# A change to a kernel

A Trainium2 kernel in Tile for eight cores. Each change is traced through the code before it is run; then its result is given, and at the end why.

## The inputs

From the reference program:

~~~python
D_MODEL = 2048
BATCH = 1
SEQ = 256
DEPTH = 2
N_MIXERS = 2
EPS = 1e-6
CONV_WIDTH = 4
SSD_EXPAND = 2
SSD_D_INNER = SSD_EXPAND * D_MODEL
SSD_HEAD_DIM = 64
SSD_HEADS = SSD_D_INNER // SSD_HEAD_DIM
SSD_GROUPS = 8
SSD_HEADS_PER_GROUP = SSD_HEADS // SSD_GROUPS
SSD_D_STATE = 128
SSD_CHUNK = 128
SSD_BC_WIDTH = SSD_GROUPS * SSD_D_STATE
SSD_CONV_DIM = SSD_D_INNER + 2 * SSD_BC_WIDTH
SSD_PROJ = SSD_D_INNER + SSD_CONV_DIM + SSD_HEADS
ML_D_INNER = 2 * D_MODEL
ML_HEADS = 8
ML_V_DIM = ML_D_INNER // ML_HEADS
ML_QK_DIM = ML_V_DIM // 2
ML_QK_WIDTH = 2 * ML_HEADS * ML_QK_DIM
ML_CHUNK = 64
ML_PROJ = ML_QK_WIDTH + 3 * ML_D_INNER + 2 * ML_HEADS
N_SSD = (DEPTH + 1) // 2
N_ML = DEPTH // 2
kernel_name = "hybrid_ssd_mlstm_adaln_trunk"
F32 = jnp.float32
~~~

The reference program's inputs, by name, type and shape, before any split over the cores:

~~~text
x: bfloat16 [1, 256, 2048]
c: bfloat16 [1, 2048]
norm_w: bfloat16 [2, 2048]
ada_w: bfloat16 [2, 2048, 6144]
ada_b: bfloat16 [2, 6144]
ssd_w_in: bfloat16 [1, 2048, 10304]
ssd_conv_w: bfloat16 [1, 4, 6144]
ssd_conv_b: bfloat16 [1, 6144]
ssd_dt_bias: bfloat16 [1, 64]
ssd_a_log: bfloat16 [1, 64]
ssd_d: bfloat16 [1, 64]
ssd_norm_w: bfloat16 [1, 4096]
ssd_w_out: bfloat16 [1, 4096, 2048]
ml_w_in: bfloat16 [1, 2048, 16400]
ml_conv_w: bfloat16 [1, 4, 4096]
ml_conv_b: bfloat16 [1, 4096]
ml_igate_b: bfloat16 [1, 8]
ml_fgate_b: bfloat16 [1, 8]
ml_norm_w: bfloat16 [1, 4096]
ml_w_out: bfloat16 [1, 4096, 2048]
final_norm_w: bfloat16 [2048]
~~~

## The kernel

This version passes the check below.

~~~python
from concourse import mybir
import concourse.bass as bass
BF = mybir.dt.bfloat16
F32 = mybir.dt.float32
AF = mybir.ActivationFunctionType
ALU = mybir.AluOpType
AX = mybir.AxisListType
ALL = ("core_a", "core_b", "hbm")
GROUPS = [list(range(8))]
EPS = 1e-6
def input_shard_spec():
    return {
        "ssd_w_out": (None, ALL, None),
        "ml_w_out": (None, ALL, None),
        "ssd_norm_w": (None, ALL),
        "ml_norm_w": (None, ALL),
        "ssd_dt_bias": (None, ALL),
        "ssd_a_log": (None, ALL),
        "ssd_d": (None, ALL),
        "ml_igate_b": (None, ALL),
        "ml_fgate_b": (None, ALL),
    }
def kernel(tc, ins, outs):
    nc = tc.nc
    pe, act, dve, pool, sp = nc.tensor, nc.scalar, nc.vector, nc.gpsimd, nc.sync
    ds = bass.ds
    pid = nc.sync.partition_id()
    apid = nc.scalar.partition_id()
    gpid = nc.gpsimd.partition_id()
    vpid = nc.vector.partition_id()
    import contextlib
    stack = contextlib.ExitStack()
    with stack:
        cst = stack.enter_context(tc.sbuf_pool(name="cst", bufs=1))
        wp = stack.enter_context(tc.sbuf_pool(name="wp", bufs=12))
        psA = stack.enter_context(tc.psum_pool(name="psA", bufs=3))
        psM = stack.enter_context(tc.psum_pool(name="psM", bufs=2))
        psY = stack.enter_context(tc.psum_pool(name="psY", bufs=1))
        psS = stack.enter_context(tc.psum_pool(name="psS", bufs=2))
        def acc_t():
            return psA.tile([128, 4, 128], F32, name="acc")
        def mm_t():
            return psM.tile([128, 512], F32, name="mm")
        def sm_t():
            return psS.tile([128, 512], F32, name="sm")
        def wchunk():
            return wp.tile([128, 16, 256], BF, name="wch")
        def t_(shape, dt, name, tag=None):
            return cst.tile(shape, dt, name=name, tag=tag or name)
        def tt(out, a, b, op):
            return dve.tensor_tensor(out=out, in0=a, in1=b, op=op)
        def sts(out, a, s, op0, b, op1):
            return dve.scalar_tensor_tensor(out=out, in0=a, scalar=s, in1=b, op0=op0, op1=op1)
        ET = mybir.EngineType
        stack.enter_context(tc.manual_schedule(engines={ET.PE, ET.Activation, ET.DVE, ET.SP}))
        identf = t_([128, 128], F32, "identf")
        dve.memset(identf[:], 1.0)
        pool.affine_select(out=identf[:], in_=identf[:], compare_op=ALU.is_equal, fill=0.0, base=0,
                           pattern=[[-1, 128]], channel_multiplier=1)
        onesb = t_([128, 128], BF, "onesb")
        dve.memset(onesb[:], 1.0)
        onesf = t_([128, 128], F32, "onesf")
        dve.memset(onesf[:], 1.0)
        zeror = t_([1, 128], F32, "zeror")
        dve.memset(zeror[:], 0.0)
        tri = t_([128, 256], F32, "tri")
        dve.memset(tri[:], 1.0)
        pool.affine_select(out=tri[:], in_=tri[:], compare_op=ALU.is_ge, fill=0.0, base=0,
                           pattern=[[1, 256]], channel_multiplier=-1)
        negm = t_([128, 128], BF, "negm")
        dve.memset(negm[:], 0.0)
        pool.affine_select(out=negm[:], in_=negm[:], compare_op=ALU.is_ge, fill=-1e30, base=0,
                           pattern=[[1, 128]], channel_multiplier=-1)
        i3 = t_([72, 8], BF, "i3")
        dve.memset(i3[:], 0.0)
        nhalf = t_([128, 1], F32, "nhalf")
        dve.memset(nhalf[:], -0.5)
        xpre = t_([128, 6, 259], BF, "xpre", "xpre")
        dve.memset(xpre[:, :, 0:3], 0.0)
        a3 = t_([72, 256], BF, "a3")
        dve.memset(a3[:], 0.0)
        rows2 = t_([64, 128], BF, "rows2")
        dve.memset(rows2[:], 0.0)
        rowsE = t_([16, 128], BF, "rowsE")
        dve.memset(rowsE[:], 0.0)
        aWb = t_([128, 16, 40], BF, "aWb", "xdt")
        dve.memset(aWb[:], 0.0)
        ones8 = t_([8, 256], F32, "ones8", "xa")
        dve.memset(ones8[:], 1.0)
        rows = t_([128, 128], BF, "rows")
        dve.memset(rows[:], 0.0)
        crow = t_([16, 128], BF, "crow")
        act.dma_start(out=crow[:], in_=ins["c"].rearrange("b (k f) -> (b k) f", f=128))
        ab = ins["ada_b"].rearrange("l (s c) -> l s c", s=3)
        def ada_bias(l):
            act.dma_start(out=rowsE[0:6, :],
                          in_=ab[l, :, ds(apid * 256, 256)].rearrange("s (j f) -> s j f", f=128))
        ada_bias(0)
        act.dma_start(out=rowsE[6:10, :], in_=ins["norm_w"][:, ds(apid * 256, 256)].rearrange("l (j f) -> l j f", f=128))
        brow = t_([1, 536], BF, "brow")
        act.dma_start(out=brow[0:1, 0:8], in_=ins["ssd_dt_bias"][0:1, :])
        act.dma_start(out=brow[0:1, 8:16], in_=ins["ssd_a_log"][0:1, :])
        act.dma_start(out=brow[0:1, 16:24], in_=ins["ssd_d"][0:1, :])
        xt = [t_([128, 2048], BF, "xt%d" % h, "hT%d" % h) for h in range(2)]
        xv = ins["x"][0].rearrange("(t p) d -> p t d", p=128)
        sp.dma_start(out=xt[0][:], in_=xv[:, 0, :])
        ada = [ins["ada_w"][l].rearrange("(k p) c -> p k c", p=128) for l in range(2)]
        def load_ada(l, s, parts=4):
            w = wchunk()
            n = 16 // parts
            for h in range(parts):
                last = sp.dma_start(out=w[:, n * h:n * h + n, :],
                                    in_=ada[l][:, n * h:n * h + n, ds(pid * 256 + s * 2048, 256)])
            return w
        w_sc0 = load_ada(0, 1)
        w_sh0 = load_ada(0, 0)
        sp.dma_start(out=xt[1][:], in_=xv[:, 1, :])
        pool.dma_start(out=rows[16:32, :], in_=ins["ssd_conv_w"][0, :, ds(gpid * 512, 512)].rearrange("k (j f) -> k j f", f=128))
        cwb = ins["ssd_conv_w"][0, :, 4096:6144].rearrange("k (b c) -> b k c", b=2)
        pool.dma_start(out=rows[32:40, :], in_=cwb[:, :, ds(gpid * 128, 128)])
        pool.dma_start(out=rows[40:42, :], in_=ins["ssd_conv_b"][0, 4096:6144].rearrange("(b c) -> b c", b=2)[:, ds(gpid * 128, 128)])
        pool.dma_start(out=brow[0:1, 24:536], in_=ins["ssd_conv_b"][0:1, ds(gpid * 512, 512)])
        pool.dma_start(out=rows[42:46, :], in_=ins["ssd_norm_w"].rearrange("l (j f) -> (l j) f", f=128))
        xo = t_([32, 2048], BF, "xo", "eBB")
        for h in range(2):
            pool.dma_start(out=xo[16 * h:16 * h + 16, :], in_=ins["x"][0, ds(gpid * 16 + 128 * h, 16), :])
        def dep(inst, on, sync, reason):
            nm = lambda x: getattr(x, "ins", x)
            tc.add_manual_dep(nm(inst), nm(on).name, mybir.DependencyInfo(
                mybir.DependencyClass.Sync if sync else mybir.DependencyClass.NoSync, mybir.DependencyReason.DATA), reason=reason)
        Wi = ins["ssd_w_in"][0].rearrange("(k p) c -> p k c", p=128)
        Wm = ins["ml_w_in"][0].rearrange("(k p) c -> p k c", p=128)
        w_dt = t_([128, 16, 8], BF, "w_dt")
        sp.dma_start(out=w_dt[:], in_=Wi[:, :, ds(pid * 8 + 10240, 8)])
        def load_cols(W, off, stride):
            w = wchunk()
            for h in range(4):
                lds.append(sp.dma_start(out=w[:, 4 * h:4 * h + 4, :], in_=W[:, 4 * h:4 * h + 4, ds(pid * stride + off, 256)]))
            return w
        lds = []
        w_x = [load_cols(Wi, 4096 + 256 * i, 512) for i in range(2)]
        ident = t_([128, 128], BF, "ident")
        dve.tensor_copy(ident[:], identf[:])
        tiny = t_([1, 2], F32, "tiny")
        def preload(f):
            act.activation(tiny[0:1, 0:1], nhalf[0:1, 0:1], f)
        cs = t_([16, 128], F32, "cs")
        act.activation(cs[:], crow[:], AF.Silu)
        ps = sm_t()
        pe.matmul(ps[:, 0:16], cs[:], identf[0:16, 0:16], start=True, stop=True)
        c2 = t_([128, 16, 2], BF, "c2")
        dve.tensor_copy(c2[:, :, 0], ps[:, 0:16])
        tt(c2[:, :, 1], ps[:, 0:16], c2[:, :, 0], ALU.subtract)
        def gemv(ps, off, w):
            for j in range(2):
                for k in range(16):
                    o = 2 * (off + j)
                    pe.matmul(ps[:, o:o + 2], w[:, k, j * 128:(j + 1) * 128], c2[:, k, :], start=(k == 0), stop=(k == 15))
        def exchange(dst, src, stream, **kw):
            with tc.collective(replica_groups=GROUPS, shared_outs=[dst], sems=1, stream=stream) as cc:
                inc = cc.remote_dma_broadcast_einops(dst, src, remote_sem=cc.sems[0], **kw)
                cc.wait_inc(cc.sems[0], inc, acquire=[dst])
                return cc.last_trigger
        def fold2(out, ps, n, bias):
            v = ps[:, 0:2 * n].rearrange("p (c two) -> p c two", two=2)
            tt(out, v[:, :, 0], bias, ALU.add)
            tt(out, out, v[:, :, 1], ALU.add)
        powx = []
        ssx = t_([128, 2], F32, "ssx")
        rx = t_([128, 2], F32, "rx")
        xTr = t_([128, 16, 256], BF, "xTr", "s2")
        xnT = [[t_([128, 8, 128], F32, "xnT%d%d" % (h, i), "n%d%d" % (h, i)) for i in range(2)] for h in range(2)]
        rbs = [t_([128, 128], F32, "rb%d" % h) for h in range(2)]
        def colscale(out, col, n=128):
            dg = t_([128, 128], F32, "dg")
            dve.tensor_scalar(out=dg[0:n, 0:n], in0=identf[0:n, 0:n], scalar1=col, scalar2=None, op0=ALU.mult)
            pe.matmul(out, onesf[0:n, :], dg[0:n, 0:n], start=True, stop=True)
        def x_square(h):
            junk = t_([128, 2048], BF, "junk", ("eAA", "eAB")[h])
            act.activation(junk[:], xt[h][:], AF.Square, accum_out=ssx[:, h:h + 1])
        def x_rstd(h):
            dve.tensor_scalar(out=ssx[:, h:h + 1], in0=ssx[:, h:h + 1], scalar1=1.0 / 2048, scalar2=EPS, op0=ALU.mult, op1=ALU.add)
            powx.append(pool.tensor_tensor(out=rx[:, h:h + 1], in0=ssx[:, h:h + 1], in1=nhalf[:], op=ALU.pow))
        def x_bcast(h):
            ps = sm_t()
            colscale(ps[:, 0:128], rx[:, h:h + 1])
            dve.tensor_copy(rbs[h][:], ps[:, 0:128])
        def x_tr(h, kk, eng):
            ps = mm_t()
            for k2 in range(4):
                k = 4 * kk + k2
                pe.matmul(ps[:, 128 * k2:128 * k2 + 128], xt[h][:, k * 128:k * 128 + 128], ident[:], start=True, stop=True)
            v = ps[:].rearrange("p (a b) -> p a b", a=4)
            o = xTr[:, 4 * kk:4 * kk + 4, 128 * h:128 * h + 128]
            if eng is act:
                act.copy(o, v)
            else:
                dve.tensor_copy(o, v)
        def x_norm(h, kks=range(4)):
            for kk in kks:
                tt(xnT[h][kk // 2][:, 4 * (kk % 2):4 * (kk % 2) + 4, :], xTr[:, 4 * kk:4 * kk + 4, 128 * h:128 * h + 128],
                   rbs[h][:].unsqueeze(1).to_broadcast([128, 4, 128]), ALU.mult)
        x_square(0)
        x_tr(0, 0, dve)
        x_tr(0, 1, dve)
        x_rstd(0)
        x_tr(0, 2, act)
        x_tr(0, 3, act)
        m0 = t_([128, 4], F32, "m0")
        M0 = t_([128, 8, 4], F32, "M0")
        ps = sm_t()
        pe.matmul(ps[:, 0:16], rowsE[:], ident[0:16, 0:16], start=True, stop=True)
        prm = t_([128, 16], F32, "prm")
        dve.tensor_copy(prm[:], ps[:, 0:16])
        psm = sm_t()
        gemv(psm, 2, w_sc0)
        x_bcast(0)
        gemv(psm, 0, w_sh0)
        x_norm(0, [0, 1])
        fold2(m0[:], psm, 4, prm[:, 0:4])
        sts(m0[:, 2:4], m0[:, 2:4], 1.0, ALU.add, prm[:, 6:8], ALU.mult)
        trig0 = exchange(M0[:], m0[:], "m0", repeat="R p f -> S p R f")
        for p_ in powx:
            dep(trig0, p_, False, "token norms before the exchange")
        dep(lds[2], trig0, True, "loads behind the modulation exchange")
        x_square(1)
        x_rstd(1)
        x_norm(0, [2, 3])
        for b in range(3):
            dve.tensor_copy(i3[32 * b:32 * b + 8, :], ident[32 * b:32 * b + 8, 32 * b:32 * b + 8])
        sel8 = t_([8, 8, 16], BF, "sel8")
        dve.tensor_copy(sel8[:], ident[0:8, 0:8].unsqueeze(2).to_broadcast([8, 8, 16]))
        for kk in range(2):
            x_tr(1, kk, act)
        prsT = t_([128, 32], F32, "prs")
        prs = prsT[:]
        hb = t_([128, 8], F32, "hb")
        hcol = t_([8, 2], F32, "hcol")
        dgx = t_([128, 4, 4, 128], BF, "dgx", "dg_c")
        def prs_make():
            ps = sm_t()
            pe.matmul(ps[:, 0:32], rows[0:64, :], ident[0:64, 16:48], start=True, stop=True)
            pe.matmul(ps[:, 32:40], onesb[0:1, :], brow[0:1, 16:24], start=True, stop=True)
            for i in range(2):
                pe.matmul(ps[0:8, 40 + i:41 + i], brow[0:1, 8 * i:8 * i + 8], onesb[0:1, 0:1], start=True, stop=True)
            dve.tensor_copy(prsT[:], ps[:, 0:32])
            dve.tensor_copy(hb[:], ps[:, 32:40])
            dve.tensor_copy(hcol[:], ps[0:8, 40:42])
        def dg_build(js, eng):
            return [eng.tensor_scalar(out=dgx[:, j, k, :], in0=ident[:], scalar1=prs[:, 4 * k + j:4 * k + j + 1], scalar2=None, op0=ALU.mult)
                    for j in js for k in range(4)]
        prs_make()
        warm = psY.tile([128, 4, 128], F32, name="yps")
        def warm_up(n):
            for _ in range(n):
                pe.matmul(warm[:], ident[:], negm[:].unsqueeze(1).to_broadcast([128, 4, 128]), start=True, stop=True)
        warm_up(4)
        w_bc = wchunk()
        Wbc = Wi[:, :, 8192:10240].rearrange("p k (b c) -> p k b c", b=2)
        for hf in range(2):
            for b in range(2):
                sp.dma_start(out=w_bc[:, 8 * hf:8 * hf + 8, 128 * b:128 * b + 128], in_=Wbc[:, 8 * hf:8 * hf + 8, b, ds(pid * 128, 128)])
        w_z = [load_cols(Wi, 256 * i, 512) for i in range(2)]
        def load_wout(name):
            Wo = ins[name][0].rearrange("(k p) d -> p k d", p=128)
            res = []
            for i in range(2):
                w = wp.tile([128, 4, 1024], BF, name="wch")
                for h in range(4):
                    sp.dma_start(out=w[:, h, :], in_=Wo[:, h, 1024 * i:1024 * i + 1024])
                res.append(w)
            return res
        sp.dma_start(out=rows2[0:6, :], in_=ab[1, :, ds(pid * 256, 256)].rearrange("s (j f) -> s j f", f=128))
        for qk in range(2):
            sp.dma_start(out=rows2[6 + 8 * qk:14 + 8 * qk, :],
                           in_=ins["ml_conv_w"][0, :, ds(pid * 256 + 2048 * qk, 256)].rearrange("k (j f) -> k j f", f=128))
        mcb = ins["ml_conv_b"][0].rearrange("(q c) -> q c", q=2)
        sp.dma_start(out=rows2[22:26, :], in_=mcb[:, ds(pid * 256, 256)].rearrange("q (j f) -> q j f", f=128))
        sp.dma_start(out=rows2[26:30, :], in_=ins["ml_norm_w"].rearrange("l (j f) -> (l j) f", f=128))
        gbr = t_([1, 2], BF, "gbr")
        sp.dma_start(out=gbr[0:1, 0:1], in_=ins["ml_igate_b"][0:1, :])
        sp.dma_start(out=gbr[0:1, 1:2], in_=ins["ml_fgate_b"][0:1, :])
        w_o1 = load_wout("ssd_w_out")
        w_a1 = [load_ada(0, 2)] + [load_ada(1, s) for s in range(2)]
        iq = len(lds)
        w_q = load_cols(Wm, 0, 256)
        w_k = load_cols(Wm, 2048, 256)
        wgr = t_([128, 16, 16], BF, "wgr")
        sp.dma_start(out=wgr[:], in_=Wm[:, :, 16384:16400])
        w_v = [load_cols(Wm, 4096 + 256 * i, 512) for i in range(2)]
        w_og = [load_cols(Wm, 8192 + 256 * i, 512) for i in range(2)]
        w_mz = [load_cols(Wm, 12288 + 256 * i, 512) for i in range(2)]
        w_o2 = load_wout("ml_w_out")
        w_g1 = load_ada(1, 2)
        fnr = t_([8, 256], BF, "fnr")
        sp.dma_start(out=fnr[:], in_=ins["final_norm_w"].rearrange("(b f) -> b f", f=256))
        Acol = t_([8, 1], F32, "Acol")
        DI = t_([128, 8, 128], BF, "DI")
        def di_make():
            for h in range(8):
                dve.tensor_scalar(out=DI[:, h, :], in0=ident[:], scalar1=hb[:, h:h + 1], scalar2=None, op0=ALU.mult)
        xres = t_([128, 16, 32], BF, "xres")
        hT = [t_([128, 16, 128], BF, "hT_%d" % h, "hT%d" % h) for h in range(2)]
        def make_h(h, engs):
            for k in range(16):
                eng = engs[k % len(engs)]
                r, j = k // 2, k % 2
                o = hT[h][:, k, :]
                if eng is act:
                    act.activation(o, xnT[h][k // 8][:, k % 8, :], AF.Identity, scale=M0[:, r, 2 + j:3 + j], bias=M0[:, r, j:j + 1])
                else:
                    x_ = eng.tensor_scalar(out=o, in0=xnT[h][k // 8][:, k % 8, :], scalar1=M0[:, r, 2 + j:3 + j],
                                           scalar2=M0[:, r, j:j + 1], op0=ALU.mult, op1=ALU.add)
                    if eng is pool:
                        last = x_
            return last
        aW = t_([128, 16, 8], F32, "aW", "sqo")
        sh2 = t_([128, 16, 2], BF, "sh2")
        tt(aW[:].rearrange("p (r j) c -> p r j c", j=2), w_dt[:].rearrange("p (r j) c -> p r j c", j=2),
           M0[:, :, 2:4].unsqueeze(3).to_broadcast([128, 8, 2, 8]), ALU.mult)
        HE = [dve, act, dve, act, dve, dve, act, dve, pool, act, dve, pool, dve, act, dve, pool]
        ph = make_h(0, HE)
        for i_ in dg_build([0, 1, 2, 3], pool):
            dep(i_, ph, False, "h first")
        dve.tensor_copy(aWb[:, :, 0:8], aW[:])
        tt(aWb[:, :, 32:40], aW[:], aWb[:, :, 0:8], ALU.subtract)
        dve.tensor_copy(sh2[:, :, 0].rearrange("p (r j) -> p r j", j=2), M0[:, :, 0:2])
        tt(sh2[:, :, 1].rearrange("p (r j) -> p r j", j=2), M0[:, :, 0:2], sh2[:, :, 0].rearrange("p (r j) -> p r j", j=2), ALU.subtract)
        preload(AF.Softplus)
        def dt_mm():
            psd = sm_t()
            psc = sm_t()
            for k in range(16):
                pe.matmul(psd[0:40, 0:256], aWb[:, k, :], xTr[:, k, :], start=(k == 0), stop=(k == 15))
            for k in range(16):
                pe.matmul(psc[0:8, 0:2], w_dt[:, k, :], sh2[:, k, :], start=(k == 0), stop=(k == 15))
            return psd, psc
        dtc = t_([8, 1], F32, "dtc")
        dlo = t_([8, 256], F32, "dlo", "rsum")
        dtr = t_([8, 256], F32, "dtr", "cvb")
        avr = t_([8, 256], F32, "avr", "x1_0")
        acs = t_([8, 256], F32, "acs", "x1_1")
        dts = t_([128, 2, 8], F32, "dts")
        amid = t_([8, 256], BF, "amid")
        ares = t_([8, 2, 256], F32, "ares", "cvq")
        na3 = t_([72, 256], BF, "na3", "xb")
        def proj(w, h_of):
            ps = acc_t()
            for j in range(2):
                for k in range(16):
                    pe.matmul(ps[:, j, :], w[:, k, 128 * j:128 * j + 128], h_of(k), start=(k == 0), stop=(k == 15))
            return ps[:, 0:2, :]
        def h1(h):
            return lambda k: hT[h][:, k, :]
        bc = t_([128, 2, 256], BF, "bc")
        xs = t_([128, 2, 512], BF, "xs")
        xdt = t_([128, 2, 512], BF, "xdt")
        gTs = [t_([128, 4, 128], BF, "gT%d" % h) for h in range(2)]
        fbs = [t_([128, 128], F32, "fb%d" % h) for h in range(2)]
        Md = {}
        Ed = {}
        BLK = {"AA": (0, 0), "AB": (0, 1), "BB": (1, 1)}
        def dt_rest(psd, psc):
            act.copy(dlo[:], psd[32:40, 0:256])
            tt(dtc[:], psc[0:8, 0:1], hcol[:, 0:1], ALU.add)
            tt(dtc[:], psc[0:8, 1:2], dtc[:], ALU.add)
            tt(dlo[:], psd[0:8, 0:256], dlo[:], ALU.add)
            for t in range(2):
                tt(dlo[:, 128 * t:128 * t + 128], dlo[:, 128 * t:128 * t + 128], rbs[t][0:8, :], ALU.mult)
            act.activation(dtr[:], dlo[:], AF.Softplus, bias=dtc[:])
            act.activation(Acol[:], hcol[:, 1:2], AF.Exp)
        def av_make():
            dve.tensor_scalar(out=avr[:], in0=dtr[:], scalar1=Acol[:], scalar2=-1.0, op0=ALU.mult, op1=ALU.mult)
            dve.tensor_tensor_scan(out=acs[:], data0=ones8[:], data1=avr[:], initial=0.0, op0=ALU.mult, op1=ALU.add)
            dve.tensor_copy(a3[0:8, :], acs[:])
            tt(ares[:, 0, :], acs[:], a3[0:8, :], ALU.subtract)
            dve.tensor_copy(amid[:], ares[:, 0, :])
            dve.tensor_copy(a3[32:40, :], ares[:, 0, :])
            tt(ares[:, 1, :], ares[:, 0, :], amid[:], ALU.subtract)
            dve.tensor_copy(a3[64:72, :], ares[:, 1, :])
            dve.tensor_scalar(out=na3[:], in0=a3[:], scalar1=-1.0, scalar2=None, op0=ALU.mult)
        def dts_make():
            ps = sm_t()
            for t in range(2):
                pe.matmul(ps[:, 8 * t:8 * t + 8], dtr[:, 128 * t:128 * t + 128], identf[0:8, 0:8], start=True, stop=True)
            dve.tensor_copy(dts[:], ps[:, 0:16].rearrange("p (t h) -> p t h", t=2))
        def e_blk(nm):
            sb, tb = BLK[nm]
            E_ = t_([128, 8, 128], F32, "E" + nm, "e" + nm)
            for q in range(2):
                ps = mm_t()
                v = ps[:].rearrange("p (a b) -> p a b", a=4)
                pe.matmul(v, na3[:, 128 * sb:128 * sb + 128], i3[:, 4 * q:4 * q + 4].unsqueeze(2).to_broadcast([72, 4, 128]),
                          start=True, stop=False, skip_group_check=True)
                for i in range(4):
                    h = 4 * q + i
                    pe.matmul(v[:, i, :], i3[:, h:h + 1].to_broadcast([72, 128]), a3[:, 128 * tb:128 * tb + 128],
                              start=False, stop=(i == 3 and sb != tb), skip_group_check=True)
                if sb == tb:
                    pe.matmul(v, ident[:], negm[:].unsqueeze(1).to_broadcast([128, 4, 128]),
                              start=False, stop=True, skip_group_check=True)
                act.activation(E_[:, 4 * q:4 * q + 4, :], v, AF.Exp)
            Ed[nm] = E_
        def xres_make():
            ps = mm_t()
            for k in range(16):
                pe.matmul(ps[:, 32 * k:32 * k + 32], xo[:, 128 * k:128 * k + 128], ident[0:32, 0:32], start=True, stop=True)
            act.copy(xres[:].rearrange("p a b -> p (a b)"), ps[:])
        def rms_col(pcol, extra=None):
            col = t_([128, 1], F32, "rcol")
            if extra is None:
                dve.tensor_scalar(out=col[:], in0=pcol, scalar1=1.0 / 512, scalar2=EPS, op0=ALU.mult, op1=ALU.add)
            else:
                sts(col[:], pcol, 1.0 / 512, ALU.mult, extra, ALU.add)
            pool.tensor_tensor(out=col[:], in0=col[:], in1=nhalf[:], op=ALU.pow)
            return col
        def conv(out, src, t0, w, b):
            dve.tensor_scalar(out=out[0], in0=src[0][:, t0:t0 + 128], scalar1=w[0][0], scalar2=b[0], op0=ALU.mult, op1=ALU.add)
            dve.tensor_scalar(out=out[1], in0=src[1][:, t0:t0 + 128], scalar1=w[1][0], scalar2=b[1], op0=ALU.mult, op1=ALU.add)
            for k in range(1, 4):
                for i in range(2):
                    sts(out[i], src[i][:, t0 + k:t0 + k + 128], w[i][k], ALU.mult, out[i], ALU.add)
        def s_x(i, h):
            ps = proj(w_x[i], h1(h))
            act.copy(xpre[:, 2 * i:2 * i + 2, 3 + 128 * h:131 + 128 * h], ps)
        def s_xconv(h):
            t0 = 128 * h
            pc = mm_t()
            pe.matmul(pc[:], onesb[0:1, :], brow[0:1, 24:536], start=True, stop=False, skip_group_check=True)
            for j in range(4):
                for k in range(4):
                    pe.matmul(pc[:, 128 * j:128 * j + 128], xpre[:, j, t0 + k:t0 + k + 128], dgx[:, j, k, :],
                              start=False, stop=(j == 3 and k == 3), skip_group_check=True)
            act.activation(xs[:, h, :], pc[:], AF.Silu)
        def s_xdt(h):
            tt(xdt[:, h, :].rearrange("p (h c) -> p h c", h=8), xs[:, h, :].rearrange("p (h c) -> p h c", h=8),
               dts[:, h, :].unsqueeze(2).to_broadcast([128, 8, 64]), ALU.mult)
        def s_bc(h):
            t0 = 128 * h
            ps = proj(w_bc, h1(h))
            act.copy(xpre[:, 4:6, 3 + t0:131 + t0], ps)
        def s_bcconv(h):
            t0 = 128 * h
            cv = t_([128, 2, 128], F32, "cvb")
            conv([cv[:, b, :] for b in range(2)], [xpre[:, 4 + b] for b in range(2)], t0,
                 [[prs[:, 16 + 4 * b + k:17 + 4 * b + k] for k in range(4)] for b in range(2)], [prs[:, 24 + b:25 + b] for b in range(2)])
            act.activation(bc[:, :, t0:t0 + 128], cv[:], AF.Silu)
        def s_cb(h):
            t0 = 128 * h
            for nm in (["AA"] if h == 0 else ["AB", "BB"]):
                sb = BLK[nm][0]
                pc = mm_t()
                pe.matmul(pc[:, 0:128], bc[:, 0, 128 * sb:128 * sb + 128], bc[:, 1, t0:t0 + 128], start=True, stop=True)
                cb = t_([128, 128], F32, "cb" + nm)
                dve.tensor_copy(cb[:], pc[:, 0:128])
                M = t_([128, 8, 128], BF, "M" + nm)
                for q in range(2):
                    tt(M[:, 4 * q:4 * q + 4, :], Ed[nm][:, 4 * q:4 * q + 4, :], cb[:].unsqueeze(1).to_broadcast([128, 4, 128]), ALU.mult)
                Md[nm] = M
        st = {}
        def s_y(h):
            yps = psY.tile([128, 4, 128], F32, name="yps")
            st["y"] = yps
            for j in range(4):
                for hh in range(2):
                    hd = 2 * j + hh
                    o = yps[64 * hh:64 * hh + 64, j, :]
                    c = slice(64 * hd, 64 * hd + 64)
                    pe.matmul(o, xs[:, h, c], DI[:, hd, :], start=True, stop=False, skip_group_check=True)
                    if h == 0:
                        pe.matmul(o, xdt[:, 0, c], Md["AA"][:, hd, :], start=False, stop=True, skip_group_check=True)
                    else:
                        pe.matmul(o, xdt[:, 0, c], Md["AB"][:, hd, :], start=False, stop=False, skip_group_check=True)
                        pe.matmul(o, xdt[:, 1, c], Md["BB"][:, hd, :], start=False, stop=True, skip_group_check=True)
        def s_z(i, h):
            st["z%d%d" % (i, h)] = proj(w_z[i], h1(h))
        def s_gate(i, h):
            if i == 0:
                st["sz"] = t_([128, 4, 128], F32, "sz")
                st["sq"] = t_([128, 4, 128], BF, "sq")
                st["pss"] = sm_t()
            sz, sq, pss, yps = st["sz"], st["sq"], st["pss"], st["y"]
            s = slice(2 * i, 2 * i + 2)
            act.activation(sz[:, s, :], st["z%d%d" % (i, h)], AF.Silu)
            tt(sz[:, s, :], yps[:, s, :], sz[:, s, :], ALU.mult)
            act.activation(sq[:, s, :], sz[:, s, :], AF.Square)
            tt(gTs[h][:, s, :], sz[:, s, :], prs[:, 26 + 2 * i:28 + 2 * i].unsqueeze(2).to_broadcast([128, 2, 128]), ALU.mult)
        def s_ss(i):
            for j in range(2 * i, 2 * i + 2):
                pe.matmul(st["pss"][:, 0:1], st["sq"][:, j, :], onesb[:, 0:1], start=(j == 0), stop=(j == 3))
        def fscale(fb, extra=None):
            col = rms_col(st["pss"][:, 0:1], extra)
            dg = t_([128, 128], F32, "dg")
            dve.tensor_scalar(out=dg[:], in0=identf[:], scalar1=col[:], scalar2=None, op0=ALU.mult)
            return dg
        def fbcast(fb, dg):
            pb = sm_t()
            pe.matmul(pb[:, 0:128], onesf[:], dg[:], start=True, stop=True)
            dve.tensor_copy(fb[:], pb[:, 0:128])
        obfs = {}
        def o_mm(w_o, y, kk):
            ps = acc_t()
            for k2 in range(4):
                k = 4 * kk + k2
                w = w_o[k // 8]
                c = (k % 8) * 128
                for j in range(4):
                    pe.matmul(ps[:, k2, :], w[:, j, c:c + 128], y[:, j, :], start=(j == 0), stop=(j == 3))
            return ps
        def o_ev(ps, fb, kk):
            if kk == 0:
                st["obf"] = t_([128, 8, 16, 16], BF, "obf", "n00")
            tt(st["obf"][:, :, 4 * kk:4 * kk + 4, :].rearrange("p s k t -> p k s t"),
               ps[:].rearrange("p k (s t) -> p k s t", s=8),
               fb[:].rearrange("p (s t) -> p s t", s=8).unsqueeze(1).to_broadcast([128, 4, 8, 16]), ALU.mult)
        def o_send(tag):
            rcv = t_([128, 8, 256], BF, "rcv", "n01")
            exchange(rcv[:], st["obf"][:].rearrange("p s k t -> p s (k t)"), tag, rearrange="R p S f -> S p R f")
            return rcv
        def o_sum(rcv, tag, on_pe):
            if not on_pe:
                sm = t_([128, 256], F32, "psum_" + tag, "rsum")
                dve.tensor_reduce(out=sm[:], in_=rcv[:].rearrange("p r f -> p f r"), axis=AX.X, op=ALU.add)
                return sm[:]
            ps = mm_t()
            for r in range(8):
                pe.matmul(ps[:, 0:256], ident[:], rcv[:, r, :], start=(r == 0), stop=(r == 7))
            return ps[:, 0:256]
        mg = t_([128, 2], F32, "mg")
        MG = t_([128, 8, 2], F32, "MG")
        m1 = t_([128, 4], F32, "m1")
        M1 = t_([128, 8, 4], F32, "M1")
        m2 = t_([128, 2], F32, "m2")
        M2 = t_([128, 8, 2], F32, "M2")
        x1 = [t_([128, 16, 16], F32, "x1_%d" % h) for h in range(2)]
        hT2 = t_([128, 2, 8, 256], BF, "hT2", "s1")
        hT2n = t_([128, 16, 256], BF, "hT2n", "s2")
        def v4(ap):
            return ap.rearrange("p (r j) t -> p r j t", r=8)
        def v3(ap):
            return ap.rearrange("p a b -> p (a b)")
        def mf(M):
            return M.unsqueeze(3).to_broadcast([128, 8, 2, 16])
        def prm2_make():
            ps = sm_t()
            pe.matmul(ps[:, 0:32], rows2[:], ident[0:64, 0:32], start=True, stop=True)
            p2 = t_([128, 32], F32, "prm2")
            dve.tensor_copy(p2[:], ps[:, 0:32])
            return p2
        def mod_gate0():
            ps = sm_t()
            gemv(ps, 0, w_a1[0])
            fold2(mg[:], ps, 2, prm[:, 4:6])
            exchange(MG[:], mg[:], "mg", repeat="R p f -> S p R f")
        def mod_1(i):
            if i == 0:
                st["pm"] = sm_t()
            gemv(st["pm"], 2 * i, w_a1[1 + i])
            if i == 1:
                fold2(m1[:], st["pm"], 4, prm2[:, 0:4])
                sts(m1[:, 2:4], m1[:, 2:4], 1.0, ALU.add, prm[:, 8:10], ALU.mult)
                tr = exchange(M1[:], m1[:], "m1", repeat="R p f -> S p R f")
                dep(lds[iq], tr, True, "loads behind the exchange")
        def b_x1(h, P1):
            X = x1[h]
            tt(v4(X[:]), P1.rearrange("p (r j t) -> p r j t", r=8, j=2), mf(MG[:]), ALU.mult)
            tt(X[:], X[:], xres[:, :, 16 * h:16 * h + 16], ALU.add)
            sqo = t_([128, 16, 16], BF, "sqo")
            act.activation(sqo[:], X[:], AF.Square)
            st["sqo"] = sqo
        def b_ss():
            pss = sm_t()
            for k in range(16):
                pe.matmul(pss[0:16, 0:1], st["sqo"][:, k, :], onesb[:, 0:1], start=(k == 0), stop=(k == 15))
            col = t_([16, 1], F32, "col16")
            dve.tensor_scalar(out=col[:], in0=pss[0:16, 0:1], scalar1=1.0 / 2048, scalar2=EPS, op0=ALU.mult, op1=ALU.add)
            pool.tensor_tensor(out=col[:], in0=col[:], in1=nhalf[0:16, :], op=ALU.pow)
            st["col"] = col
        def b_h2(h):
            xa = t_([128, 16, 16], F32, "xa")
            pb = sm_t()
            colscale(pb[:, 0:16], st["col"][:], 16)
            tt(xa[:], x1[h][:], pb[:, 0:16].unsqueeze(1).to_broadcast([128, 16, 16]), ALU.mult)
            hown = t_([128, 16, 16], BF, "hown")
            tt(v4(xa[:]), v4(xa[:]), mf(M1[:, :, 2:4]), ALU.mult)
            tt(v4(hown[:]), v4(xa[:]), mf(M1[:, :, 0:2]), ALU.add)
            tr = exchange(hT2[:, h], v3(hown[:]), "h2%d" % h, repeat="R p f -> S p R f")
            if h == 0:
                dep(lds[iq + 4], tr, True, "loads behind the exchange")
            for k in range(0, 16, 2):
                pool.tensor_copy(hT2n[:, k:k + 2, 128 * h:128 * h + 128].rearrange("p k (r t) -> p k r t", r=8),
                                 hT2[:, h, :, 16 * k:16 * k + 32].rearrange("p r (k t) -> p k r t", k=2))
        s_x(0, 0)
        for kk in range(2, 4):
            x_tr(1, kk, act)
        x_bcast(1)
        psd, psc = dt_mm()
        x_norm(1)
        dt_rest(psd, psc)
        s_x(1, 0)
        xres_make()
        make_h(1, HE)
        av_make()
        s_x(0, 1)
        e_blk("AA")
        s_bc(0)
        dts_make()
        e_blk("AB")
        e_blk("BB")
        s_x(1, 1)
        preload(AF.Silu)
        s_bcconv(0)
        di_make()
        s_xconv(0)
        s_xdt(0)
        s_z(0, 0)
        s_cb(0)
        s_z(1, 0)
        s_y(0)
        s_gate(0, 0)
        s_gate(1, 0)
        s_bc(1)
        s_ss(0)
        s_ss(1)
        dg = fscale(fbs[0])
        s_bcconv(1)
        s_xconv(1)
        s_xdt(1)
        p0 = o_mm(w_o1, gTs[0], 0)
        fbcast(fbs[0], dg)
        for kk in range(4):
            o_ev(p0, fbs[0], kk)
            if kk < 3:
                p0 = o_mm(w_o1, gTs[0], kk + 1)
        rcvA = o_send("x1a")
        s_cb(1)
        prm2 = prm2_make()
        mod_gate0()
        s_z(0, 1)
        mod_1(0)
        s_y(1)
        s_gate(0, 1)
        s_z(1, 1)
        s_ss(0)
        s_gate(1, 1)
        mod_1(1)
        s_ss(1)
        dg = fscale(fbs[1])
        P1A = o_sum(rcvA, "x1a", False)
        b_x1(0, P1A)
        p0 = o_mm(w_o1, gTs[1], 0)
        fbcast(fbs[1], dg)
        o_ev(p0, fbs[1], 0)
        p0 = o_mm(w_o1, gTs[1], 1)
        b_ss()
        o_ev(p0, fbs[1], 1)
        p0 = o_mm(w_o1, gTs[1], 2)
        b_h2(0)
        o_ev(p0, fbs[1], 2)
        p0 = o_mm(w_o1, gTs[1], 3)
        o_ev(p0, fbs[1], 3)
        rcvB = o_send("x1b")
        wg = t_([128, 16, 2], BF, "wg")
        for i in range(2):
            dve.tensor_copy(wg[:, :, i:i + 1], wgr[:, :, ds(vpid + 8 * i, 1)])
        gb = t_([128, 2], F32, "gb")
        ps = sm_t()
        pe.matmul(ps[:, 0:2], onesb[0:1, :], gbr[0:1, :], start=True, stop=True)
        dve.tensor_copy(gb[:], ps[:, 0:2])
        dve.tensor_scalar(out=gb[:, 1:2], in0=gb[:, 1:2], scalar1=-1.0, scalar2=None, op0=ALU.mult)
        gcol = t_([128, 2, 2], F32, "gcol")
        uc = t_([128, 2], F32, "uc")
        MtA = t_([1, 2, 128], F32, "MtA")
        nMt = t_([1, 2, 128], F32, "nMt")
        nFM = t_([1, 2, 128], F32, "nFM")
        EE = {nm: t_([128, 128], F32, "EE" + nm) for nm in BLK}
        PP = {nm: t_([128, 128], BF, "PP" + nm) for nm in BLK}
        em = t_([128, 2], F32, "em")
        mx = t_([128, 2, 2], F32, "mx")
        qpre = t_([128, 4, 259], BF, "qpre", "xpre")
        dve.memset(qpre[:, :, 0:3], 0.0)
        qkT = t_([128, 4, 256], BF, "qkT", "MAA")
        vb = t_([128, 2, 512], BF, "vb", "MAB")
        yTs = [t_([128, 4, 128], BF, "yT%d" % h, "gT%d" % h) for h in range(2)]
        fb2 = [t_([128, 128], F32, "fbm%d" % h, "fb%d" % h) for h in range(2)]
        def h2(h):
            return lambda k: hT2[:, h, :, 16 * k:16 * k + 16]
        def nms(h):
            return ["AA"] if h == 0 else ["AB", "BB"]
        def m_qk(i, h):
            t0 = 128 * h
            ps = proj((w_q, w_k)[i], h2(h))
            act.copy(qpre[:, 2 * i:2 * i + 2, 3 + t0:131 + t0], ps)
        def m_gates(h):
            t0 = 128 * h
            pg = sm_t()
            for k in range(16):
                pe.matmul(pg[:, 0:2], hT2n[:, k, t0:t0 + 128], wg[:, k, :], start=(k == 0), stop=(k == 15))
            dve.tensor_scalar(out=gcol[:, h, 0:1], in0=pg[:, 0:1], scalar1=gb[:, 0:1], scalar2=None, op0=ALU.add)
            act.activation(gcol[:, h, 1:2], pg[:, 1:2], AF.Softplus, scale=-1.0, bias=gb[:, 1:2])
        def m_scan(h):
            pr = sm_t()
            pe.matmul(pr[0:1, 0:128], gcol[:, h, 1:2], tri[:, 0:128], start=True, stop=False)
            if h:
                pe.matmul(pr[0:1, 0:128], gcol[:, 0, 1:2], onesf[:], start=False, stop=False)
            pe.matmul(pr[0:1, 0:128], gcol[:, h, 0:1], identf[:], start=False, stop=True)
            pe.matmul(pr[0:1, 128:256], gcol[:, h, 1:2], tri[:, 0:128], start=True, stop=(h == 0))
            if h:
                pe.matmul(pr[0:1, 128:256], gcol[:, 0, 1:2], onesf[:], start=False, stop=True)
            pe.matmul(pr[:, 256:257], tri[:, 0:128], gcol[:, h, 1:2], start=True, stop=False)
            if h:
                pe.matmul(pr[:, 256:257], onesf[:], gcol[:, 0, 1:2], start=False, stop=False)
            pe.matmul(pr[:, 256:257], identf[:], gcol[:, h, 0:1], start=False, stop=True)
            dve.tensor_tensor_scan(out=MtA[:, h, :], data0=zeror[:], data1=pr[0:1, 0:128],
                                   initial=(0.0 if h == 0 else MtA[:, 0, 127:128]), op0=ALU.max, op1=ALU.max)
            dve.tensor_copy(uc[:, h:h + 1], pr[:, 256:257])
            dve.tensor_scalar(out=nMt[:, h, :], in0=MtA[:, h, :], scalar1=-1.0, scalar2=None, op0=ALU.mult)
            tt(nFM[:, h, :], pr[0:1, 128:256], MtA[:, h, :], ALU.subtract)
        def m_E(h):
            pE = sm_t()
            for i, nm in enumerate(nms(h)):
                diag = BLK[nm][0] == BLK[nm][1]
                o = pE[:, 128 * i:128 * i + 128]
                pe.matmul(o, onesf[0:1, :], nMt[:, h, :], start=True, stop=not diag, skip_group_check=True)
                if diag:
                    pe.matmul(o, ident[:], negm[:], start=False, stop=True, skip_group_check=True)
            pe.matmul(pE[:, 256:257], nFM[:, h, :], onesf[0:1, 0:1], start=True, stop=True)
            for i, nm in enumerate(nms(h)):
                act.activation(EE[nm][:], pE[:, 128 * i:128 * i + 128], AF.Exp, bias=uc[:, BLK[nm][0]:BLK[nm][0] + 1])
            act.activation(em[:, h:h + 1], pE[:, 256:257], AF.Exp)
        def m_conv(h, ii):
            t0 = 128 * h
            if ii[0] == 0:
                st["cv"] = t_([128, 4, 128], F32, "cvq")
            col = lambda i, k: prm2[:, 6 + 8 * (i // 2) + 2 * k + i % 2:7 + 8 * (i // 2) + 2 * k + i % 2]
            conv([st["cv"][:, i, :] for i in ii], [qpre[:, i] for i in ii], t0,
                 [[col(i, k) for k in range(4)] for i in ii], [prm2[:, 22 + i:23 + i] for i in ii])
        def m_silu(h):
            t0 = 128 * h
            act.activation(qkT[:, :, t0:t0 + 128], st["cv"][:], AF.Silu)
        def m_S(h):
            t0 = 128 * h
            pS = mm_t()
            for i, nm in enumerate(nms(h)):
                sb = BLK[nm][0]
                for j in range(2):
                    pe.matmul(pS[:, 128 * i:128 * i + 128], qkT[:, 2 + j, 128 * sb:128 * sb + 128], qkT[:, j, t0:t0 + 128],
                              start=(j == 0), stop=(j == 1))
            for i, nm in enumerate(nms(h)):
                sts(PP[nm][:], pS[:, 128 * i:128 * i + 128], 1.0 / 16, ALU.mult, EE[nm][:], ALU.mult)
        def m_v(i, h):
            t0 = 128 * h
            ps = acc_t()
            for k in range(16):
                pe.matmul(ps[:, 0:2, :].rearrange("p a b -> p (a b)"), hT2n[:, k, t0:t0 + 128], w_v[i][:, k, :], start=(k == 0), stop=(k == 15))
            act.mul(vb[:, h, 256 * i:256 * i + 256], ps[:, 0:2, :].rearrange("p a b -> p (a b)"), 0.5)
        def m_num(h):
            nm_ = nms(h)
            pd = sm_t()
            for i, nm in enumerate(nm_):
                pe.matmul(pd[:, 0:1], PP[nm][:], onesb[:, 0:1], start=(i == 0), stop=(i == len(nm_) - 1))
            nps = psY.tile([128, 4, 128], F32, name="yps")
            st["n"] = nps
            for j in range(4):
                c = slice(128 * j, 128 * j + 128)
                for i, nm in enumerate(nm_):
                    pe.matmul(nps[:, j, :], vb[:, BLK[nm][0], c], PP[nm][:], start=(i == 0), stop=(i == len(nm_) - 1))
            m = mx[:, h, :]
            dve.tensor_copy(m[:, 0:1], pd[:, 0:1])
            sts(m[:, 0:1], m[:, 0:1], -1.0, ALU.mult, m[:, 0:1], ALU.max)
            tt(m[:, 0:1], m[:, 0:1], em[:, h:h + 1], ALU.max)
            sts(m[:, 1:2], m[:, 0:1], EPS, ALU.mult, m[:, 0:1], ALU.mult)
        def m_om(i, h):
            st["o%d%d" % (i, h)] = proj(w_og[i], h2(h))
        def m_o(i, h):
            if i == 0:
                st["og"] = t_([128, 4, 128], F32, "og", "sz")
                st["gn%d" % h] = t_([128, 4, 128], F32, "gn%d" % h, ("MBB", "eAB")[h])
                st["sq"] = t_([128, 4, 128], BF, "sq")
                st["pss"] = sm_t()
            og, gn, sq = st["og"], st["gn%d" % h], st["sq"]
            s = slice(2 * i, 2 * i + 2)
            act.activation(og[:, s, :], st["o%d%d" % (i, h)], AF.Tanh, scale=0.5)
            sts(v3(og[:, s, :]), v3(og[:, s, :]), 1.0, ALU.add, v3(st["n"][:, s, :]), ALU.mult)
            act.activation(sq[:, s, :], og[:, s, :], AF.Square)
            tt(gn[:, s, :], og[:, s, :], prm2[:, 26 + 2 * i:28 + 2 * i].unsqueeze(2).to_broadcast([128, 2, 128]), ALU.mult)
        def m_z(i, h):
            if i == 0:
                st["szm"] = t_([128, 4, 128], F32, "szm", "eAA")
            s = slice(2 * i, 2 * i + 2)
            ps = proj(w_mz[i], h2(h))
            act.activation(st["szm"][:, s, :], ps, AF.Silu)
            tt(yTs[h][:, s, :], st["gn%d" % h][:, s, :], st["szm"][:, s, :], ALU.mult)
        def mod_2():
            ps = sm_t()
            gemv(ps, 0, w_g1)
            fold2(m2[:], ps, 2, prm2[:, 4:6])
            exchange(M2[:], m2[:], "m2", repeat="R p f -> S p R f")
        fin = [t_([128, 8, 256], BF, "fin%d" % h, "n1%d" % h) for h in range(2)]
        ov = outs[0][0].rearrange("(h r t) (b d) -> h b t r d", h=2, t=16, b=8)
        fnw = t_([128, 256], BF, "fnw")
        def f_x2(h, P2):
            X = t_([128, 16, 16], F32, "x2", "eBB")
            tt(v4(X[:]), P2.rearrange("p (r j t) -> p r j t", r=8, j=2), mf(M2[:]), ALU.mult)
            tt(X[:], X[:], x1[h][:], ALU.add)
            sqf = t_([128, 16, 16], F32, "sqf")
            act.activation(sqf[:], X[:], AF.Square)
            xb = t_([128, 4, 2, 2, 16], BF, "xb")
            st["xb"] = xb
            for q in range(4):
                dve.tensor_copy(xb[:, q].rearrange("p f k t -> p k f t"), X[:, 4 * q:4 * q + 4, :].rearrange("p (k f) t -> p k f t", k=2))
            ss = t_([128, 16], F32, "ss")
            dve.tensor_reduce(out=ss[:], in_=sqf[:].rearrange("p k t -> p t k"), axis=AX.X, op=ALU.add)
            ss8 = t_([128, 8, 16], F32, "ss8")
            st["ss8"] = ss8
            dve.tensor_copy(ss8[:], ss[:].unsqueeze(1).to_broadcast([128, 8, 16]))
        def f_mm():
            xb = st["xb"]
            pf = mm_t()
            for q in range(4):
                for f in range(2):
                    pe.matmul(pf[32 * q:32 * q + 32, 128 * f:128 * f + 128], xb[:, q, f].rearrange("p k t -> p (k t)"), ident[:], start=True, stop=True)
            pss = sm_t()
            pe.matmul(pss[:, 0:1], st["ss8"][:].rearrange("p a b -> p (a b)"), onesf[:, 0:1], start=True, stop=True)
            r2 = t_([128, 1], F32, "r2")
            dve.tensor_scalar(out=r2[:], in0=pss[:, 0:1], scalar1=1.0 / 2048, scalar2=EPS, op0=ALU.mult, op1=ALU.add)
            pool.tensor_tensor(out=r2[:], in0=r2[:], in1=nhalf[:], op=ALU.pow)
            fo = t_([128, 256], BF, "fo")
            st["fo"] = fo
            sts(fo[:], pf[:, 0:256], r2[:], ALU.mult, fnw[:], ALU.mult)
        def f_send(h):
            exchange(fin[h][:], st["fo"][:], "fin%d" % h, repeat="R p f -> S p R f")
        def f_out(h):
            for b in range(8):
                (sp if b % 2 == 0 else act).dma_start(out=ov[h, b], in_=fin[h][16 * b:16 * b + 16, :, :])
        m_qk(0, 0)
        P1B = o_sum(rcvB, "x1b", False)
        b_x1(1, P1B)
        m_qk(1, 0)
        b_ss()
        m_conv(0, [0, 1])
        m_gates(0)
        m_v(0, 0)
        b_h2(1)
        m_conv(0, [2, 3])
        m_scan(0)
        m_v(1, 0)
        m_E(0)
        m_silu(0)
        m_S(0)
        m_om(0, 0)
        m_num(0)
        m_o(0, 0)
        m_om(1, 0)
        s_ss(0)
        m_o(1, 0)
        m_qk(0, 1)
        s_ss(1)
        dgA = fscale(fb2[0], mx[:, 0, 1:2])
        m_qk(1, 1)
        fbcast(fb2[0], dgA)
        m_conv(1, [0, 1])
        m_gates(1)
        m_z(0, 0)
        m_conv(1, [2, 3])
        m_scan(1)
        m_v(0, 1)
        m_E(1)
        m_silu(1)
        m_z(1, 0)
        m_v(1, 1)
        m_S(1)
        m_num(1)
        m_om(0, 1)
        m_o(0, 1)
        p0 = o_mm(w_o2, yTs[0], 0)
        for kk in range(4):
            o_ev(p0, fb2[0], kk)
            if kk < 3:
                p0 = o_mm(w_o2, yTs[0], kk + 1)
        rcvA = o_send("x2a")
        mod_2()
        m_om(1, 1)
        m_o(1, 1)
        s_ss(0)
        ps = sm_t()
        pe.matmul(ps[:, 0:256], sel8[:].rearrange("p a b -> p (a b)"), fnr[:], start=True, stop=True)
        dve.tensor_copy(fnw[:], ps[:, 0:256])
        m_z(0, 1)
        s_ss(1)
        dgB = fscale(fb2[1], mx[:, 1, 1:2])
        m_z(1, 1)
        fbcast(fb2[1], dgB)
        P2 = o_sum(rcvA, "x2a", False)
        f_x2(0, P2)
        p0 = o_mm(w_o2, yTs[1], 0)
        o_ev(p0, fb2[1], 0)
        f_mm()
        f_send(0)
        for kk in range(1, 4):
            p0 = o_mm(w_o2, yTs[1], kk)
            o_ev(p0, fb2[1], kk)
        rcvB = o_send("x2b")
        f_out(0)
        P2 = o_sum(rcvB, "x2b", True)
        f_x2(1, P2)
        f_mm()
        f_send(1)
        f_out(1)
~~~

## The check

Each version is built for the chip and then run in the instruction-level simulator with its race detector on. The run must end, and the outputs must be finite and agree with the reference within bounds. A version can fail by a data race, a semaphore race, a deadlock, NaN or inf, wrong values, a read of memory that it has not written, or a refusal by the build. The simulator fills memory that was never written with NaN and refuses most reads of bytes that still belong to an earlier tile. Tile gives a tile its slot at its first write; tiles of one tag take their slots in the order in which the code first writes them, while other ready work may be reordered; a deadlock over slots is found when the kernel is built.

## Change 1, to the kernel above

~~~diff
--- before.py
+++ after.py
@@ -181,9 +181,12 @@
         def x_rstd(h):
             dve.tensor_scalar(out=ssx[:, h:h + 1], in0=ssx[:, h:h + 1], scalar1=1.0 / 2048, scalar2=EPS, op0=ALU.mult, op1=ALU.add)
             powx.append(pool.tensor_tensor(out=rx[:, h:h + 1], in0=ssx[:, h:h + 1], in1=nhalf[:], op=ALU.pow))
-        def x_bcast(h):
+        def x_bc_mm(h):
             ps = sm_t()
             colscale(ps[:, 0:128], rx[:, h:h + 1])
+            return ps
+        def x_bcast(h):
+            ps = x_bc_mm(h)
             dve.tensor_copy(rbs[h][:], ps[:, 0:128])
         def x_tr(h, kk, eng):
             ps = mm_t()
@@ -226,11 +229,7 @@
         x_square(1)
         x_rstd(1)
         x_norm(0, [2, 3])
-        for b in range(3):
-            dve.tensor_copy(i3[32 * b:32 * b + 8, :], ident[32 * b:32 * b + 8, 32 * b:32 * b + 8])
-        sel8 = t_([8, 8, 16], BF, "sel8")
-        dve.tensor_copy(sel8[:], ident[0:8, 0:8].unsqueeze(2).to_broadcast([8, 8, 16]))
-        for kk in range(2):
+        for kk in range(4):
             x_tr(1, kk, act)
         prsT = t_([128, 32], F32, "prs")
         prs = prsT[:]
@@ -249,12 +248,12 @@
         def dg_build(js, eng):
             return [eng.tensor_scalar(out=dgx[:, j, k, :], in0=ident[:], scalar1=prs[:, 4 * k + j:4 * k + j + 1], scalar2=None, op0=ALU.mult)
                     for j in js for k in range(4)]
-        prs_make()
+        rb_ps = x_bc_mm(1)
         warm = psY.tile([128, 4, 128], F32, name="yps")
         def warm_up(n):
             for _ in range(n):
                 pe.matmul(warm[:], ident[:], negm[:].unsqueeze(1).to_broadcast([128, 4, 128]), start=True, stop=True)
-        warm_up(4)
+        warm_up(2)
         w_bc = wchunk()
         Wbc = Wi[:, :, 8192:10240].rearrange("p k (b c) -> p k b c", b=2)
         for hf in range(2):
@@ -320,8 +319,7 @@
            M0[:, :, 2:4].unsqueeze(3).to_broadcast([128, 8, 2, 8]), ALU.mult)
         HE = [dve, act, dve, act, dve, dve, act, dve, pool, act, dve, pool, dve, act, dve, pool]
         ph = make_h(0, HE)
-        for i_ in dg_build([0, 1, 2, 3], pool):
-            dep(i_, ph, False, "h first")
+        dve.tensor_copy(rbs[1][:], rb_ps[:, 0:128])
         dve.tensor_copy(aWb[:, :, 0:8], aW[:])
         tt(aWb[:, :, 32:40], aW[:], aWb[:, :, 0:8], ALU.subtract)
         dve.tensor_copy(sh2[:, :, 0].rearrange("p (r j) -> p r j", j=2), M0[:, :, 0:2])
@@ -591,57 +589,61 @@
                 pool.tensor_copy(hT2n[:, k:k + 2, 128 * h:128 * h + 128].rearrange("p k (r t) -> p k r t", r=8),
                                  hT2[:, h, :, 16 * k:16 * k + 32].rearrange("p r (k t) -> p k r t", k=2))
         s_x(0, 0)
-        for kk in range(2, 4):
-            x_tr(1, kk, act)
-        x_bcast(1)
         psd, psc = dt_mm()
         x_norm(1)
         dt_rest(psd, psc)
+        make_h(1, HE)
+        prs_make()
+        for i_ in dg_build([0, 1, 2, 3], pool):
+            dep(i_, ph, False, "h first")
+        for b in range(3):
+            dve.tensor_copy(i3[32 * b:32 * b + 8, :], ident[32 * b:32 * b + 8, 32 * b:32 * b + 8])
+        sel8 = t_([8, 8, 16], BF, "sel8")
+        dve.tensor_copy(sel8[:], ident[0:8, 0:8].unsqueeze(2).to_broadcast([8, 8, 16]))
         s_x(1, 0)
         xres_make()
-        make_h(1, HE)
         av_make()
         s_x(0, 1)
         e_blk("AA")
+        s_x(1, 1)
+        e_blk("AB")
         s_bc(0)
-        dts_make()
-        e_blk("AB")
         e_blk("BB")
-        s_x(1, 1)
         preload(AF.Silu)
         s_bcconv(0)
-        di_make()
+        dts_make()
         s_xconv(0)
         s_xdt(0)
+        di_make()
+        s_bc(1)
+        s_xconv(1)
+        s_bcconv(1)
         s_z(0, 0)
         s_cb(0)
+        s_xdt(1)
         s_z(1, 0)
         s_y(0)
         s_gate(0, 0)
         s_gate(1, 0)
-        s_bc(1)
         s_ss(0)
+        s_cb(1)
         s_ss(1)
         dg = fscale(fbs[0])
-        s_bcconv(1)
-        s_xconv(1)
-        s_xdt(1)
+        s_z(0, 1)
+        fbcast(fbs[0], dg)
         p0 = o_mm(w_o1, gTs[0], 0)
-        fbcast(fbs[0], dg)
         for kk in range(4):
             o_ev(p0, fbs[0], kk)
             if kk < 3:
                 p0 = o_mm(w_o1, gTs[0], kk + 1)
         rcvA = o_send("x1a")
-        s_cb(1)
-        prm2 = prm2_make()
-        mod_gate0()
-        s_z(0, 1)
-        mod_1(0)
         s_y(1)
         s_gate(0, 1)
         s_z(1, 1)
         s_ss(0)
+        prm2 = prm2_make()
+        mod_gate0()
+        mod_1(0)
         s_gate(1, 1)
         mod_1(1)
         s_ss(1)
~~~

### Trace

1. Hunks in order.
 - `x_bcast` is split: `x_bc_mm(h)` does the `dg` and PE part into an `sm` PSUM tile and returns it.
 - The `i3` and `sel8` copies leave the early section, and `x_tr(1, kk, act)` now runs for kk 0 to 3 there.
 - The early `prs_make()` becomes `rb_ps = x_bc_mm(1)`, and `warm_up(4)` becomes 2.
 - After `make_h(0, HE)`, the `dg_build` loop gives way to `dve.tensor_copy(rbs[1][:], rb_ps[:, 0:128])`.
 - The main sequence is reordered: `make_h(1)`, `prs_make`, `dg_build` and the `i3`/`sel8` copies come after `dt_rest`; `dts_make`, `di_make`, `s_bc(1)`, the second convolutions, `s_cb(1)`, `s_z(0,1)`, `prm2_make`, `mod_gate0` and `mod_1(0)` move.

2. `rb_ps` in psS (2 slots). It is written by `colscale` and read by the DVE copy after `make_h(0)`. No other `sm_t()` lies between, because `prs_make` left. The next two are `psd` and `psc`; one may wait for that copy. The copy precedes `dt_mm` in the code and needs nothing from it. Closed.

3. `rbs[1]` readers: `x_norm(1)` and `dt_rest` (`rbs[t][0:8, :]`). Both follow the copy on DVE, and Tile adds the dependency. `rx[:, 1:2]` comes from `x_rstd(1)`, before `x_bc_mm(1)`. Closed.

4. `x_tr(1, 2)` and `x_tr(1, 3)` read `xt[1]` and write `xTr` through two `mm` slots, drained by ACT. `hT_1` shares tag `hT1` with `xt[1]` and is first written in `make_h(1)`, later. In order.

5. The `prs_make` move. It is the writer of `prsT`, `hb` and `hcol`: `dve.tensor_copy(hcol[:], ps[0:8, 40:42])`. Who reads these before the new call? `prs` is read by `dg_build`, `s_bcconv` and `s_gate`, all later. `hb` is read by `di_make`, later. `hcol` is read inside `dt_rest`:
 `tt(dtc[:], psc[0:8, 0:1], hcol[:, 0:1], ALU.add)` and `act.activation(Acol[:], hcol[:, 1:2], AF.Exp)`.

6. The new order reads `psd, psc = dt_mm()`, `x_norm(1)`, `dt_rest(psd, psc)`, `make_h(1, HE)`, `prs_make()`. So `dt_rest` is traced before the only writer of `hcol`. Could another line fill it? `hcol = t_([8, 2], F32, "hcol")` has its own tag and no memset, unlike `a3`, `rows` or `aWb`. The early call that used to write it is the removed `-prs_make()`. No earlier write exists.

7. Could scheduling put the write first? DVE is listed in `manual_schedule`, so its instructions keep code order, and the add into `dtc` precedes the copy into `hcol`. A dependency on a later write would in any case be write-after-read. The read of 8 x 1 floats therefore meets a tile with no first write, hence no slot or only unwritten bytes. Were the bytes taken anyway, NaN would go through `dtc` into `dtr` and on through `acs`.

8. Remaining: tag `cvb`. `dtr` and the `cv` of `s_bcconv` share one slot, and `s_bcconv(0)` now precedes `dts_make()`, the last reader of `dtr`. The first `conv` instruction on DVE would wait for the PE matmul of `dts_make`. That matmul needs `dtr`, `identf` and an `sm` slot, none of them from `conv`; PE is not behind DVE there. No cycle is shown.

9. `i3` and `sel8`: first readers are `e_blk("AA")` and the late `fnw` matmul, both after the moved copies. `dgx` is built by pool before `s_xconv(0)`. `dts` is written before `s_xdt(0)`.

10. psA, 3 slots: `s_z(0,1)` holds one across four `o_mm` tiles, which alternate in the other two. psS late: `pss` of half 1 and `pm` are live together, two slots, with the `prm2_make` and `mod_gate0` tiles drained before `pm`. `prm2` is made before `mod_1(1)` uses it. Both fit.

11. Weighing: the slot order on `cvb` is unusual but has no cycle. The `hcol` read in `dt_rest` ahead of its only writer holds on every schedule and comes earliest. The forecast is a refused read of never-written memory, with NaN only as its later consequence.

Verdict before the run: it reads memory that it has not written, or goes out of bounds (chance of passing: 3 in 100).

### Result

The version read memory that it had not written, or went out of bounds.

~~~text
concourse.bass_interp.WorkerFailure: Worker process crashed during simulation: 1 (exit code 1), 2 (exit code 1), 5 (exit code 1), 6 (exit code 1), 7 (exit code 1), 8 (exit code 1)
Worker 1 raised RuntimeError: Attempt to read data for sbuf tensor hcol_364 (id: 52) accessed memory that's uninitialized
(The other workers' errors are in this exception's `raised`, and on stderr.)
~~~

## Trying a fix

Step 6 found it: worker 1's uninitialized `hcol_364` (id 52) is the `hcol` that `dt_rest` reads before `prs_make()`. The call must go before `dt_mm()`: between it and `dt_rest`, `psd` and `psc` would hold both `sm` slots that `prs_make` needs.

~~~diff
--- before.py
+++ after.py
@@ -590,9 +590,9 @@
                                  hT2[:, h, :, 16 * k:16 * k + 32].rearrange("p r (k t) -> p k r t", k=2))
         s_x(0, 0)
+        prs_make()
         psd, psc = dt_mm()
         x_norm(1)
         dt_rest(psd, psc)
         make_h(1, HE)
-        prs_make()
         for i_ in dg_build([0, 1, 2, 3], pool):
             dep(i_, ph, False, "h first")
~~~

`hcol` is now written before both reads, and `prs` and `hb` still precede theirs. While `rb_ps` holds one `sm` slot, `prs_make` takes the other; both are drained by DVE copies ahead of `x_norm(1)`, so `psd` and `psc` fit. The main risk left is tag `cvb`: `s_bcconv(0)` waits on DVE for the PE read of `dtr` in `dts_make`, which needs nothing from that convolution. The later four-tile `sm` sequence also fits two slots. A pass is likely. Chance of passing: 83 in 100.

The patched version passed the check.

The run confirms that `prs_make()` ahead of `dt_mm()` gives `hcol` its writer in time, and that the `cvb` and `sm` slots named in the forecast work out; the patched version was not run on a chip. The patch cures the fault. It gives up one part of the change: the `prs_make` matmuls and copies no longer come after `make_h(1, HE)`. The spot just before `s_x(0, 0)` would also serve by the code, but was not run.

## Why change 1 failed

The bytes of a tile that an instruction like the add in `dt_rest` reads must be written by an instruction traced before it: a write traced later can only be ordered after the read. That unwritten memory may as a rule not be read comes from the check's text and the message; the order follows from Tile recording each dependency as the code is traced. Before the change, the `prs_make()` ahead of `warm_up(4)` protected these lines.

By the code, a chip (not run) would take leftover SBUF bytes as the dt bias and A-log, and these reach `dtr` and `Acol`, so results would be harmed too.

The trace in hindsight. The forecast was right. Step 6 decided it, and step 7 rules out a rescue by reordering. Step 7 left open "no slot or only unwritten bytes"; the message settles that the read was refused as uninitialized. The doubt in step 8 over the `cvb` tag is settled as to the build: a deadlock over slots is found there, and this version got past it, since it crashed "during simulation". For the run it is answered by the patched version, which keeps `s_bcconv(0)` ahead of `dts_make()` and passed. The trace named no second fault, and the run of the patched version showed none.

To carry over. When a helper that writes tiles is moved later, list every tile it writes and find the first reader of each, including readers inside other helpers such as `dt_rest`.
